# A change to a kernel

A Trainium2 kernel in raw Bass. Each change is traced through the code before it is run; then its result is given, and at the end why.

## The inputs

From the reference program:

~~~python
D_MODEL = 1024
BATCH = 1
SEQ = 2048
DEPTH = 1
D_MIX = D_MODEL
D_HYENA = D_MIX // 2
D_POOL = D_MIX - D_HYENA
HYENA_ORDER = 2
SHORT_CONV = 3
FILTER_EMB = 33
FILTER_HIDDEN = 64
FILTER_INNER = 2
DECAY_TARGET = 1e-2
FAST_DECAY_PCT = 0.3
SLOW_DECAY_PCT = 1.5
POOL_WINDOWS = (2, 4, 8, 16)
N_POOL_GROUPS = len(POOL_WINDOWS)
POOL_GROUP = D_POOL // N_POOL_GROUPS
D_HY_STREAMS = (HYENA_ORDER + 1) * D_HYENA
D_IN_PROJ = D_HY_STREAMS + D_HYENA + 2 * D_POOL
DEEPNORM_ALPHA = (2.0 * DEPTH) ** 0.25
DEEPNORM_BETA = (8.0 * DEPTH) ** -0.25
LN_EPS = 1e-5
kernel_name = "hybrid_hyena_pool_adaln_deepnorm_encoder"
_drawn_inputs = setup_inputs
def setup_inputs(seed: int = 0) -> dict:
    key = jax.random.key(seed)
    ks = jax.random.split(key, 21)
    f32 = jnp.float32
    def nrm(k, shape, scale):
        return jax.random.normal(k, shape, f32) * scale
    n = DEPTH
    return {
        "x": nrm(ks[0], (BATCH, SEQ, D_MODEL), 1.0),
        "c": nrm(ks[1], (BATCH, D_MODEL), 1.0),
        "w_ada": nrm(ks[2], (n, D_MODEL, 3 * D_MODEL), 0.5 * D_MODEL ** -0.5),
        "b_ada": nrm(ks[3], (n, 3 * D_MODEL), 0.02),
        "w_in": nrm(ks[4], (n, D_MODEL, D_IN_PROJ), D_MODEL ** -0.5),
        "b_in": nrm(ks[5], (n, D_IN_PROJ), 0.02),
        "conv_w": nrm(ks[6], (n, SHORT_CONV, D_HY_STREAMS), SHORT_CONV ** -0.5),
        "conv_b": nrm(ks[7], (n, D_HY_STREAMS), 0.02),
        "filt_w1": nrm(ks[8], (n, FILTER_EMB, FILTER_HIDDEN), FILTER_EMB ** -0.5),
        "filt_b1": nrm(ks[9], (n, FILTER_HIDDEN), 0.1),
        "filt_w_inner": nrm(ks[10], (n, FILTER_INNER, FILTER_HIDDEN, FILTER_HIDDEN), FILTER_HIDDEN ** -0.5),
        "filt_b_inner": nrm(ks[11], (n, FILTER_INNER, FILTER_HIDDEN), 0.1),
        "filt_w_out": nrm(ks[12], (n, FILTER_HIDDEN, HYENA_ORDER * 2 * D_HYENA),
                          FILTER_HIDDEN ** -0.5 * (SEQ / 8.0) ** -0.5),
        "filt_freq": 1.0 + nrm(ks[13], (n, FILTER_HIDDEN), 0.1),
        "hyena_bias": nrm(ks[14], (n, HYENA_ORDER, D_HYENA), 1.0),
        "pool_w": nrm(ks[15], (n, N_POOL_GROUPS, POOL_GROUP, POOL_GROUP), POOL_GROUP ** -0.5),
        "pool_scale": 1.0 + nrm(ks[16], (n, D_POOL), 0.1),
        "w_out": nrm(ks[17], (n, D_MIX, D_MODEL), D_MIX ** -0.5 * DEEPNORM_BETA),
        "b_out": nrm(ks[18], (n, D_MODEL), 0.02),
        "ln_g": 1.0 + nrm(ks[19], (n, D_MODEL), 0.05),
        "ln_b": nrm(ks[20], (n, D_MODEL), 0.02),
    }
def setup_inputs(seed=0):
    import zlib
    import numpy as np
    out = dict(_drawn_inputs(seed))
    spreads = {}
    factors = {'b_in': 3.832, 'pool_scale': 8.0, 'b_out': 8.0, 'ln_b': 2.95}
    for name, (base, spread) in spreads.items():
        noise = np.random.default_rng([zlib.crc32(name.encode()), seed]).standard_normal(out[name].shape)
        drawn = base * np.exp(spread * noise) if base else spread * noise
        out[name] = jnp.asarray(drawn.astype(out[name].dtype))
    for name, factor in factors.items():
        out[name] = (out[name] * factor).astype(out[name].dtype)
    return out
~~~

## The kernel

This version passes the check below. Parts that the changes do not touch are left out, as marked.

~~~python
from contextlib import ExitStack
import math
import numpy as np
import concourse.bass as bass
from concourse import mybir
F32 = mybir.dt.float32
F32R = mybir.dt.float32r
ALU = mybir.AluOpType
ACT = mybir.ActivationFunctionType
P = 128
D = 1024
L = 2048
DH = 512
NF = 2 * L
N1 = 32
KT = D // P
PROJ = 3 * DH + DH + 2 * DH
EMB, HID = 33, 64
GS = L // P
GF = NF // P
NPAIR = N1 // 2
CH = 512
# ... lines 23 to 35 left out
def shape_tables():
# ... lines 37 to 73 left out
    bands = (EMB - 1) // 2
# ... lines 75 to 83 left out
    for gi, win in enumerate(WINDOWS):
# ... lines 85 to 89 left out
    return {
        "t_w1f": w1f, "t_w1s": w1s, "t_iw1": iw1, "t_dft": dft,
        "t_f0": _hilo(f0, 2), "t_i0": _hilo(inv, 2), "t_z": z2,
# ... lines 93 to 99 left out
def f32(ap):
    return ap.bitcast(F32)
def plain(eng, sem, value):
    eng.wait_ge(sem, value)
def after(eng, sem, count):
    if not (isinstance(count, int) and count <= 0):
        eng.wait_ge(sem, count)
U = 4
# ... lines 108 to 118 left out
                    step(it, b - lag)
    it = 0
    while it < bodies:
        if it < first or it in peel:
            body(it)
            it += 1
            continue
        end = min([p for p in peel if p > it] + [bodies])
        with eng.Fori(it, end) as i:
            body(i)
        it = end
    body(bodies, max(lag for _, lag in steps))
class Scope:
    def __init__(self, nc, tag):
        self.nc, self.tag, self.ctx, self.semaphores = nc, tag, ExitStack(), []
    def __enter__(self):
        return self
    def __exit__(self, *a):
        self.ctx.__exit__(*a)
        if self.semaphores:
            self.nc.clear_and_free_semaphores(self.semaphores)
            self.nc.all_engine_barrier()
    def sb(self, name, shape, dt=F32):
        return self.ctx.enter_context(self.nc.sbuf_tensor(f"{self.tag}_{name}", shape, dt))
    def ps(self, name, shape):
        return self.ctx.enter_context(self.nc.psum_tensor(f"{self.tag}_{name}", shape, F32))
    def sem(self, name):
        self.semaphores.append(self.nc.alloc_semaphore(f"{self.tag}_{name}"))
        return self.semaphores[-1]
    def sems(self, name, n=2):
        return [self.sem(f"{name}{i}") for i in range(n)]
    def block(self):
        return self.ctx.enter_context(self.nc.Block())
def front(nc, t, hfil, wfil, tabs, scale1, shift, rows):
    MAGIC = 1.5 * 2.0 ** 23
    C1 = 6.28125
    C2 = 2 * math.pi - C1
    PI = 3.1415925
    HL = L // 2
    with Scope(nc, "net") as s:
        feat = s.sb("feat", [P, L])
        wl = s.sb("wl", [P, 3, P])
        cols = s.sb("cols", [P, 4])
        arg = s.sb("arg", [P, 2, HL])
        turn = s.sb("turn", [P, 2, HL])
        h = s.sb("h", [P, 2, HL])
        wa = s.sb("wa", [P, KT, 3 * D])
        acc = s.sb("acc", [P, 2 * D])
        wraw = s.sb("wraw", [P, 2, DH])
        c_in = s.sb("c_in", [P, KT])
        c_silu = s.sb("c_silu", [P, KT])
        b_cols = s.sb("b_cols", [P, 16])
        b_gate = s.sb("b_gate", [1, D])
        b_out = s.sb("b_out", [1, D])
        gate = s.sb("gate", [1, 2, D])
        ones = s.sb("ones", [P, 1])
        ps = s.ps("ps", [P, 4, CH])
        ps_cols = s.ps("ps_cols", [P, 16])
        ps_gate = s.ps("ps_gate", [P, 2, CH])
        zeroed, loaded, step, split_hi, split_lo, copied = (
            s.sem(n) for n in ("zeroed", "loaded", "step", "split_hi", "split_lo", "copied"))
        lin_done, arg_done, turn_done, fold_done, sin_done = (
# ... lines 181 to 203 stand in the diff
            sp.dma_start(rows, gate[:, :, :]).then_inc(rows_out, 16)
            sp.wait_ge(rows_out, 16)
            sp.wait_ge(copied, 16)
        @block.gpsimd
        def _(pool):
            nc.gpsimd.memset(wl[:, :, :], 0.0).then_inc(zeroed, 1)
            pool.wait_ge(zeroed, 1)
            nc.gpsimd.memset(f32(hfil[0:64, :, 64:128, :]), 0.0).then_inc(zeroed, 1)
            pool.wait_ge(zeroed, 2)
            nc.gpsimd.memset(f32(hfil[64:128, :, 0:64, :]), 0.0).then_inc(zeroed, 1)
            pool.wait_ge(zeroed, 3)
            nc.gpsimd.memset(ones[:, :], 1.0).then_inc(zeroed, 1)
        @block.tensor
        def _(pe):
            def layer_product(layer):
                src, k = (feat, 2 * EMB) if layer == 0 else (h[:, :, :].rearrange("p a b -> p (a b)"), P)
                for a in range(2):
                    if layer:
                        pe.wait_ge(sin_done[a], layer)
                    for c in range(2 * a, 2 * a + 2):
                        mm = nc.tensor.matmul(ps[:, c, :], wl[0:k, layer, :], src[0:k, c * CH:(c + 1) * CH],
                                              start=True, stop=True)
                    mm.then_inc(lin_done[a], 1)
            def gate_product(q):
                pe.wait_ge(g_in[q], 16)
                for k in range(KT):
# ... lines 230 to 248 stand in the diff
                dve.wait_ge(w_in[k], 16)
                if k == 0:
                    dve.wait_ge(silu_done, 1)
                    nc.vector.tensor_scalar(acc[:, :], wa[:, 0, 0:2 * D], c_silu[:, 0:1], None,
                                            ALU.mult).then_inc(acc_done, 1)
                else:
                    dve.wait_ge(acc_done, k)
                    nc.vector.scalar_tensor_tensor(out=acc[:, :], in0=wa[:, k, 0:2 * D], scalar=c_silu[:, k:k + 1],
                                                   in1=acc[:, :], op0=ALU.mult, op1=ALU.add).then_inc(acc_done, 1)
            n = 0
            for layer in range(3):
                for a in range(2):
                    dve.wait_ge(lin_done[a], layer + 1)
                    if layer:
# ... lines 263 to 268 stand in the diff
                        nc.vector.scalar_tensor_tensor(out=arg[:, a, :], in0=turn[:, a, :], scalar=-c,
                                                       in1=arg[:, a, :], op0=ALU.mult, op1=ALU.add).then_inc(step, 1)
                        n += 1
# ... lines 272 to 283 stand in the diff
                nc.vector.tensor_tensor(hfil[hs, 1, hs, :], h[hs, :, :].rearrange("p a (c g) -> p (a c) g", g=GF),
# ... lines 285 to 291 stand in the diff
                                           op0=ALU.add, op1=ALU.add).then_inc(cols_done, 1)
            nc.vector.tensor_tensor(gate[:, 0, :], ps_gate[0:1, :, :].rearrange("p a b -> p (a b)"), b_gate[:, :],
                                    ALU.add).then_inc(gate_done, 1)
            dve.wait_ge(gate_done, 1)
# ... lines 296 to 317 stand in the diff
                    act.wait_ge(arg_done[a], layer + 1)
                    nc.scalar.activation(turn[:, a, :], arg[:, a, :], ACT.Copy, scale=1.0 / (2 * math.pi),
                                         bias=MAGIC).then_inc(turn_done[a], 1)
                    act.wait_ge(turn_done[a], 2 * layer + 1)
                    nc.scalar.activation(turn[:, a, :], turn[:, a, :], ACT.Copy, bias=-MAGIC).then_inc(turn_done[a], 1)
                for a in range(2):
                    act.wait_ge(fold_done[a], layer + 1)
                    nc.scalar.activation(h[:, a, :], arg[:, a, :], ACT.Sin).then_inc(sin_done[a], 1)
                if layer == 1:
                    act.wait_ge(wraw_in, 32)
                    nc.scalar.activation(wfil[:, 0, :, :], wraw[:, :, :], ACT.Copy).then_inc(whi_done, 1)
            for a in range(2):
                act.wait_ge(sin_done[a], 3)
            for half in range(2):
                hs = slice(64 * half, 64 * half + 64)
                nc.scalar.activation(hfil[hs, 0, hs, :], h[hs, :, :].rearrange("p a (c g) -> p (a c) g", g=GF),
                                     ACT.Copy).then_inc(split_hi, 1)
def filter_stage1(nc, t, tabs, hfil, wfil, xf):
    with Scope(nc, "fs1") as s:
        e0 = s.sb("e0", [1, P])
        hs_ = [s.sb(f"hs{b}", [P, 2, P], F32R) for b in range(2)]
        tab = [s.sb(f"tab{b}", [P, 2, P], F32R) for b in range(4)]
        dec = [s.sb(f"dec{b}", [P, DH]) for b in range(4)]
        kf = [s.sb(f"k{b}", [P, 2, DH]) for b in range(2)]
        bias = kf[1]
        khi = [s.sb(f"khi{b}", [P, 2, DH], F32R) for b in range(2)]
        klo = [s.sb(f"klo{b}", [P, 2, DH], F32R) for b in range(2)]
        gen_ps = [s.ps(f"gen{b}", [P, 2, CH]) for b in range(2)]
        s1_ps = [s.ps(f"s1{b}", [P, 2, CH]) for b in range(2)]
        loaded, copied, e0_set = (s.sem(n) for n in ("loaded", "copied", "e0_set"))
        dec_in, tab_in = (s.sems(n, 4) for n in ("dec_in", "tab_in"))
        hs_ready, gen_done, k_done, hi_done, lo_done, s1_done, evac_done = (
            s.sems(n) for n in ("hs_ready", "gen_done", "k_done", "hi_done", "lo_done", "s1_done", "evac_done"))
        block = s.block()
        @block.sync
        def _(sp):
            sp.dma_start(bias[0:1, :, :], t["hyena_bias"][0:1, :, :]).then_inc(loaded, 16)
            def load(it, b):
                slot, used = at(it, b, 4)
                two, used2 = at(it, b - 4, 2)
                if not (isinstance(it, int) and it == 0):
                    after(sp, k_done[two], used2 + 1)
                    after(sp, s1_done[two], used2 + 1)
                    sp.wait_ge(copied, 16)
                sp.dma_start(dec[slot][:, :], t["t_decay"][4 * it + b, :, :]).then_inc(dec_in[slot], 16)
                sp.dma_start(f32(tab[slot][:, :, :]), tabs["w1f"][4 * it + b, :, :, :]).then_inc(tab_in[slot], 16)
                if isinstance(it, int) and U * it + b == FIRST_TABS - 1:
                    sp.dma_start(tabs["w1f"][FIRST_TABS:], t["t_w1f"][FIRST_TABS:]).then_inc(copied, 16)
            pipeline(sp, GF, [(load, 0)])
            for n in ("dft", "f0", "i0"):
                sp.dma_start(tabs[n], t["t_" + n]).then_inc(copied, 16)
            sp.wait_ge(copied, 64)
        @block.gpsimd
        def _(pool):
            nc.gpsimd.memset(e0[:, :], 0.0).then_inc(e0_set, 1)
            pool.wait_ge(e0_set, 1)
            nc.gpsimd.memset(e0[:, 0:1], 1.0).then_inc(e0_set, 1)
            pool.wait_ge(e0_set, 2)
            for n in range(GF):
                after(pool, gen_done[n % 2], n // 2)
                nc.gpsimd.tensor_copy(hs_[n % 2][:, :, :], hfil[:, :, :, n]).then_inc(hs_ready[n % 2], 1)
        @block.tensor
        def _(pe):
            def gen(it, b):
# ... lines 382 to 385 left out
                for o in range(2):
                    mm = mm3(nc, gen_ps[r][:, o, :], (hs_[r][:, 0, :], hs_[r][:, 1, :]),
                             (wfil[:, 0, o, :], wfil[:, 1, o, :]), True, not first)
# ... lines 389 to 402 left out
            pe.wait_ge(loaded, 16)
# ... lines 404 to 406 left out
        def _(dve):
# ... lines 408 to 416 left out
            def low(it, b):
# ... lines 418 to 420 left out
                nc.vector.tensor_tensor(klo[r][:, :, :], kf[r][:, :, :], f32(khi[r][:, :, :]),
                                        ALU.subtract).then_inc(lo_done[r], 1)
            pipeline(dve, GF, [(window, 0), (low, 1)])
        @block.scalar
        def _(act):
# ... lines 426 to 430 left out
            def evac(it, b):
                r, used = at(it, b, 2)
                act.wait_ge(s1_done[r], used + 1)
                plain(act, loaded, 16)
                nc.scalar.activation(xf[:, :, 4 * it + b, :], s1_ps[r][:, :, :], ACT.Copy).then_inc(evac_done[r], 1)
            act.wait_ge(loaded, 16)
            pipeline(act, GF, [(high, 0), (evac, 2)])
class Dft:
# ... lines 439 to 442 left out
    def load(self, eng, tabs, sem):
        eng.dma_start(f32(self.fwd0[:, :, :, :]), tabs["f0"][:, :, :, :]).then_inc(sem, 16)
        eng.dma_start(f32(self.gen[:, :, :, :]), tabs["dft"][:, :, :, :]).then_inc(sem, 16)
        eng.dma_start(f32(self.inv0[:, :, :, :]), tabs["i0"][:, :, :, :]).then_inc(sem, 16)
# ... lines 447 to 459 left out
def filter_stage2(nc, tabs, xf, kfreq):
    with Scope(nc, "fs2") as s:
# ... lines 462 to 467 left out
        tabs_in = s.sem("tabs_in")
# ... lines 469 to 520 left out
        def _(dve):
            def low(it, b):
# ... lines 523 to 526 left out
                nc.vector.tensor_tensor(alo[r4][:, :, :], a[r4][:, :, :], f32(ahi[r4][:, :, :]),
                                        ALU.subtract).then_inc(lo_done[r4], 1)
# ... lines 529 to 534 left out
def project(nc, t, tabs, scale1, shift, uhi, ulo, vx, g2, yp):
    with Scope(nc, "prj") as s:
        ws = [s.sb(f"ws{b}", [P, KT, P]) for b in range(2)]
        whi = [s.sb(f"whi{b}", [P, KT, P], F32R) for b in range(2)]
        wlo = [s.sb(f"wlo{b}", [P, KT, P], F32R) for b in range(2)]
# ... lines 540 to 556 left out
        xs = [cv[b][:, 0:L].rearrange("p (j d) -> p j d", d=D) for b in range(2)]
        xs.append(st[:, :, :].rearrange("p (j e) c -> p j (e c)", j=2))
        eye_in = s.sem("eye_in")
        x_in = s.sems("x_in", 3)
        xt_done, u_done, uhi_done, ulo_done = (s.sems(n, 4) for n in ("xt_done", "u_done", "uhi_done", "ulo_done"))
        consts, copied, pad_set, pwhi_done, pwlo_done = (
            s.sem(n) for n in ("consts", "copied", "pad_set", "pwhi_done", "pwlo_done"))
        w_in, whi_done, wlo_done, conv_step, conv_done, prj_last, bcol_set = (
            s.sems(n) for n in ("w_in", "whi_done", "wlo_done", "conv_step", "conv_done", "prj_last", "bcol_set"))
        prj_done, bank_read, tr_done, tr_read = (s.sems(n, 4) for n in ("prj_done", "bank_read", "tr_done", "tr_read"))
        st_stored, g2_done, g2_stored, pool_step, phi_done, plo_done, mix_done, yp_part, yp_stored = (
            s.sem(n) for n in ("st_stored", "g2_done", "g2_stored", "pool_step",
                               "phi_done", "plo_done", "mix_done", "yp_part", "yp_stored"))
        block = s.block()
        wsrc = t["w_in"][0, :, :].rearrange("(k p) n -> p k n", p=P)
        stf = st[:, :, :].rearrange("p g c -> p (g c)")
        @block.sync
        def _(sp):
            def load(it, b, tile):
                after(sp, wlo_done[b], it)
                sp.dma_start(ws[b][:, :, :], wsrc[:, :, bass.ds(tile * P, P)]).then_inc(w_in[b], 16)
            def copy_tables(g):
                for n in ("w1s", "iw1"):
                    src = t["t_" + n]
                    sp.dma_start(tabs[n][g, :, :, :, :], src[g, :, :, :, :]).then_inc(copied, 16)
# ... lines 582 to 597 left out
            with nc.allow_non_contiguous_dma(reason="columns of small vectors"):
# ... lines 599 to 641 left out
        def _(pool):
# ... lines 643 to 645 left out
            def low_weights(it, b):
                pool.wait_ge(whi_done[b], it + 1)
                nc.gpsimd.tensor_tensor(wlo[b][:, :, :], ws[b][:, :, :], f32(whi[b][:, :, :]),
                                        ALU.subtract).then_inc(wlo_done[b], 1)
            low_weights(0, 0)
            low_weights(0, 1)
            for tc in range(4):
                for k in range(1, KT, 2):
                    j, use = k % 4, 2 * tc + k // 4
                    pool.wait_ge(uhi_done[j], use + 1)
                    nc.gpsimd.tensor_tensor(ulo[:, k, tc * CH:(tc + 1) * CH], ut[j][:, :],
                                            f32(uhi[:, k, tc * CH:(tc + 1) * CH]), ALU.subtract).then_inc(ulo_done[j], 1)
            for it in range(1, 12):
                for b in range(2):
                    pool.wait_ge(w_in[b], 16 * it + 16)
                    after(pool, prj_last[b], it)
                    nc.gpsimd.tensor_copy(whi[b][:, :, :], ws[b][:, :, :]).then_inc(whi_done[b], 1)
                    low_weights(it, b)
        @block.tensor
        def _(pe):
            def turn_x(tc):
                for h in (2 * tc, 2 * tc + 1):
                    pe.wait_ge(x_in[h % 3], 16 * (h // 3) + 16)
                for k in range(KT):
# ... lines 670 to 675 left out
            def proj_chunk(it, b, c):
                if c == 0:
                    pe.wait_ge(wlo_done[b], it + 1)
                after(pe, bank_read[c], 2 * it + b)
                for k in range(KT):
                    mm = mm3(nc, pp[c][:, :], (whi[b][:, k, :], wlo[b][:, k, :]),
                             (uhi[:, k, c * CH:(c + 1) * CH], ulo[:, k, c * CH:(c + 1) * CH]), k == 0, k == KT - 1)
# ... lines 683 to 686 left out
            def turn(it, b):
                pe.wait_ge(conv_done[b], it + 1)
                src = cv[b][:, 0:L].rearrange("p (c g) -> p g c", g=GS)
                for j in range(4):
                    after(pe, tr_read[j], 2 * it + b)
                    for i in range(4):
                        mm = nc.tensor.transpose(px[j][:, i * P:(i + 1) * P], src[:, 4 * j + i, :], eye[:, :])
# ... lines 694 to 730 left out
        def _(act):
# ... lines 732 to 758 left out
            def high_u(tc):
                for k in range(KT):
# ... lines 761 to 772 left out
            for b in range(2):
                act.wait_ge(w_in[b], 16)
                nc.scalar.activation(whi[b][:, :, :], ws[b][:, :, :], ACT.Copy).then_inc(whi_done[b], 1)
# ... lines 776 to 821 left out
        def _(dve):
            def conv(it, b, n, tile, dst):
                for c in range(4):
                    dve.wait_ge(bank_read[c], n + 1)
                nc.vector.tensor_scalar(dst[:, 0:L], row[:, PAD - 1:PAD - 1 + L], cw[:, 0, bass.ds(tile, 1)],
                                        cb[:, bass.ds(tile, 1)], ALU.mult, ALU.add).then_inc(conv_step[b], 1)
                dve.wait_ge(conv_step[b], 2 * it + 1)
                nc.vector.scalar_tensor_tensor(out=dst[:, 0:L], in0=row[:, PAD:PAD + L], scalar=cw[:, 1, bass.ds(tile, 1)],
                                               in1=dst[:, 0:L], op0=ALU.mult, op1=ALU.add).then_inc(conv_step[b], 1)
                dve.wait_ge(conv_step[b], 2 * it + 2)
                nc.vector.scalar_tensor_tensor(out=dst[:, 0:L], in0=row[:, PAD + 1:PAD + 1 + L],
                                               scalar=cw[:, 2, bass.ds(tile, 1)], in1=dst[:, 0:L],
                                               op0=ALU.mult, op1=ALU.add).then_inc(conv_done[b], 1)
            for tc in range(4):
                for k in range(KT + 1):
                    if k < KT:
# ... lines 838 to 842 left out
                    if k % 2:
                        j, use = (k - 1) % 4, 2 * tc + (k - 1) // 4
                        dve.wait_ge(uhi_done[j], use + 1)
                        nc.vector.tensor_tensor(ulo[:, k - 1, tc * CH:(tc + 1) * CH], ut[j][:, :],
                                                f32(uhi[:, k - 1, tc * CH:(tc + 1) * CH]),
                                                ALU.subtract).then_inc(ulo_done[j], 1)
            dve.wait_ge(pwhi_done, 1)
            nc.vector.tensor_tensor(pwhl[:, 1, :, :], pw[:, :, :], f32(pwhl[:, 0, :, :]), ALU.subtract).then_inc(pwlo_done, 1)
# ... lines 851 to 875 left out
            for i, win in enumerate(WINDOWS):
# ... lines 877 to 881 left out
                src, n, k = row, 1, 0
# ... lines 883 to 885 left out
                while n < win:
                    dst = bufs[(levels - k) % 2]
                    width = L + win - 2 * n
                    dve.wait_ge(pool_step, step)
                    nc.vector.tensor_tensor(dst[:, lo_edge:lo_edge + width], src[:, lo_edge:lo_edge + width],
                                            src[:, lo_edge + n:lo_edge + n + width], ALU.add).then_inc(pool_step, 1)
                    step += 1
                    src, n, k = dst, 2 * n, k + 1
                dve.wait_ge(pool_step, step)
                nc.vector.tensor_tensor(src[:, lo_edge:lo_edge + h], src[:, lo_edge:lo_edge + h],
                                        edge[:, i, 0, 0:h], ALU.mult).then_inc(pool_step, 1)
                step += 1
                if h > 1:
                    e = lo_edge + L
                    nc.vector.tensor_tensor(src[:, e - h + 1:e], src[:, e - h + 1:e],
# ... lines 901 to 903 left out
                nc.vector.scalar_tensor_tensor(out=bufs[0][:, 0:L], in0=src[:, lo_edge:lo_edge + L], scalar=1.0 / win,
                                               in1=row[:, PAD:PAD + L], op0=ALU.mult, op1=ALU.subtract
# ... lines 906 to 908 left out
                def low_pooled(c):
                    dve.wait_ge(phi_done, 4 * i + c + 1)
                    nc.vector.tensor_tensor(phl[c % 2][:, 1, :], bufs[0][:, c * CH:(c + 1) * CH],
                                            f32(phl[c % 2][:, 0, :]), ALU.subtract).then_inc(plo_done, 1)
# ... lines 913 to 922 left out
def signal_stage1(nc, vx, tabs, dft, x):
    with Scope(nc, "ss1") as s:
# ... lines 925 to 929 left out
        tabs_in = s.sem("tabs_in")
# ... lines 931 to 964 left out
                r4, used4 = at(it, b, 4)
                act.wait_ge(z_in[r4], 16 * used4 + 16)
                after(act, mm_done[r], used)
                nc.scalar.activation(zhi[r][:, :], z[r4][:, :], ACT.Copy).then_inc(hi_done[r], 1)
            def evac(it, b):
                r, used = at(it, b, 2)
                act.wait_ge(mm_done[r], used + 1)
                plain(act, z_in[0], 16)
                nc.scalar.activation(x[:, 0, 4 * it + b, :], ps[r][:, 0, :], ACT.Copy).then_inc(out0[r], 1)
            pipeline(act, GS, [(high, 0), (evac, 1)])
        @block.vector
        def _(dve):
            def low(it, b):
                r, used = at(it, b, 2)
                r4, _ = at(it, b, 4)
                dve.wait_ge(hi_done[r], used + 1)
                after(dve, mm_done[r], used)
                nc.vector.tensor_tensor(zlo[r][:, :], z[r4][:, :], f32(zhi[r][:, :]),
                                        ALU.subtract).then_inc(lo_done[r], 1)
            def evac(it, b):
                r, used = at(it, b, 2)
                dve.wait_ge(mm_done[r], used + 1)
                nc.vector.tensor_copy(x[:, 1, 4 * it + b, :], ps[r][:, 1, :]).then_inc(out1[r], 1)
            pipeline(dve, GS, [(low, 0), (evac, 1)])
def spectrum_product(nc, tag, dft, x, kfreq, prefetch=()):
    with Scope(nc, tag) as s:
        a = [s.sb(f"a{b}", [P, 2, DH]) for b in range(2)]
        ahi = [s.sb(f"ahi{b}", [P, 2, DH], F32R) for b in range(2)]
        alo = [s.sb(f"alo{b}", [P, 2, DH], F32R) for b in range(2)]
        kf = [s.sb(f"kf{b}", [P, 2, DH]) for b in range(2)]
        by_re = [s.sb(f"by_re{b}", [P, 2, DH]) for b in range(2)]
        by_im = [s.sb(f"by_im{b}", [P, 2, DH]) for b in range(2)]
        y = [s.sb(f"y{b}", [P, 2, DH]) for b in range(2)]
        yhi = [s.sb(f"yhi{b}", [P, 2, DH], F32R) for b in range(2)]
        ylo = [s.sb(f"ylo{b}", [P, 2, DH], F32R) for b in range(2)]
        out = [s.sb(f"out{b}", [P, 2, DH]) for b in range(2)]
        real = s.sb("real", [1, 2, DH])
        u_ps = [s.ps(f"u{b}", [P, 2, CH]) for b in range(2)]
        b_ps = [s.ps(f"b{b}", [P, 2, CH]) for b in range(2)]
        real_bins, fetched = s.sem("real_bins"), s.sem("fetched")
        a_in, k_in, ahi_done, alo_done, u_done, mul_done, y_done, yhi_done, ylo_done, b_done, out_done, stored = (
            s.sems(n) for n in ("a_in", "k_in", "ahi_done", "alo_done", "u_done", "mul_done", "y_done", "yhi_done",
                                "ylo_done", "b_done", "out_done", "stored"))
        block = s.block()
        def rows(q, i):
            slot = 2 * q + i
            r = slot % 16
            return x[8 * r:8 * r + 8, slot // 16, :, :]
        @block.sync
        def _(sp):
            def load(q):
                b, it = q % 2, q // 2
                after(sp, alo_done[b], it)
                for i in range(2):
                    sp.dma_start(a[b][:, i, :], rows(q, i)).then_inc(a_in[b], 16)
                after(sp, mul_done[b], 2 * it)
                sp.dma_start(kf[b][:, :, :], kfreq[q, :, :, :]).then_inc(k_in[b], 16)
            def store(q):
                sp.wait_ge(out_done[q % 2], q // 2 + 1)
                for i in range(2):
                    sp.dma_start(rows(q, i), out[q % 2][:, i, :]).then_inc(stored[q % 2], 16)
            load(0)
# ... lines 1027 to 1035 stand in the diff
                store(q)
            for b in range(2):
                sp.wait_ge(stored[b], 16 * NPAIR)
            if prefetch:
                sp.wait_ge(fetched, 16 * len(prefetch))
        @block.gpsimd
        def _(pool):
            for q in range(NPAIR):
                r, used = q % 2, q // 2
                pool.wait_ge(mul_done[r], 2 * used + 2)
                after(pool, ylo_done[r], used)
                nc.gpsimd.tensor_tensor(y[r][:, 0, :], by_re[r][:, 0, :], by_im[r][:, 1, :],
                                        ALU.subtract).then_inc(y_done[r], 1)
                nc.gpsimd.tensor_tensor(y[r][:, 1, :], by_re[r][:, 1, :], by_im[r][:, 0, :],
                                        ALU.add).then_inc(y_done[r], 1)
        @block.tensor
        def _(pe):
            def first(it, b):
                return isinstance(it, int) and U * it + b == 0
            def fwd(it, b):
                r, used = at(it, b, 2)
                pe.wait_ge(alo_done[r], used + 1)
                after(pe, mul_done[r], 2 * used)
                dft.passes(nc, u_ps[r], ahi[r], alo[r], False, first(it, b)).then_inc(u_done[r], 1)
            def inv(it, b):
                r, used = at(it, b, 2)
                pe.wait_ge(ylo_done[r], used + 1)
                after(pe, out_done[r], used)
                dft.passes(nc, b_ps[r], yhi[r], ylo[r], True, first(it, b)).then_inc(b_done[r], 1)
            pipeline(pe, NPAIR, [(fwd, 0), (inv, 2)])
        @block.scalar
        def _(act):
            def ahigh(it, b):
                r, used = at(it, b, 2)
                act.wait_ge(a_in[r], 32 * used + 32)
                after(act, u_done[r], used)
                nc.scalar.activation(ahi[r][:, :, :], a[r][:, :, :], ACT.Copy).then_inc(ahi_done[r], 1)
            def yhigh(it, b):
                r, used = at(it, b, 2)
                act.wait_ge(y_done[r], 2 * used + 2)
                if isinstance(it, int) and U * it + b == 0:
                    act.wait_ge(real_bins, 2)
                after(act, b_done[r], used)
                nc.scalar.activation(yhi[r][:, :, :], y[r][:, :, :], ACT.Copy).then_inc(yhi_done[r], 1)
            def evac(it, b):
                r, used = at(it, b, 2)
                act.wait_ge(b_done[r], used + 1)
                after(act, stored[r], 32 * used)
                nc.scalar.activation(out[r][:, :, :], b_ps[r][:, :, :], ACT.Copy).then_inc(out_done[r], 1)
            pipeline(act, NPAIR, [(evac, 5), (yhigh, 3), (ahigh, 0)])
        @block.vector
        def _(dve):
            def alow(it, b):
                r, used = at(it, b, 2)
                dve.wait_ge(ahi_done[r], used + 1)
                after(dve, u_done[r], used)
                nc.vector.tensor_tensor(alo[r][:, :, :], a[r][:, :, :], f32(ahi[r][:, :, :]),
                                        ALU.subtract).then_inc(alo_done[r], 1)
            def ylow(it, b):
                r, used = at(it, b, 2)
                dve.wait_ge(yhi_done[r], used + 1)
                after(dve, b_done[r], used)
                nc.vector.tensor_tensor(ylo[r][:, :, :], y[r][:, :, :], f32(yhi[r][:, :, :]),
                                        ALU.subtract).then_inc(ylo_done[r], 1)
# ... lines 1100 to 1117 left out
def between_orders(nc, vx, tabs, x):
    with Scope(nc, "mid") as s:
# ... lines 1120 to 1144 left out
        def _(pool):
            for g in range(GS):
# ... lines 1147 to 1149 left out
                nc.gpsimd.tensor_tensor(xlo[r][:, :, :], x[:, :, g, :], f32(xhi[r][:, :, :]),
                                        ALU.subtract).then_inc(xlo_done[r], 1)
# ... lines 1152 to 1195 left out
        def _(dve):
# ... lines 1197 to 1202 left out
            def zlow(it, b):
# ... lines 1204 to 1206 left out
                nc.vector.tensor_tensor(zlo[r][:, :], z[r][:, :], f32(zhi[r][:, :]),
                                        ALU.subtract).then_inc(zlo_done[r], 1)
# ... lines 1209 to 1213 left out
def last_inverse(nc, t, tabs, x, rows, ya, whl):
    with Scope(nc, "fin") as s:
# ... lines 1216 to 1218 left out
        wf = [s.sb(f"wf{b}", [P, D]) for b in range(2)]
        gate = s.sb("gate", [P, D])
# ... lines 1221 to 1224 left out
        eye_in, gate_in = s.sem("eye_in"), s.sem("gate_in")
        z_done, tr_done = s.sems("z_done"), s.sems("tr_done")
        tab_in = s.sems("tab_in", 4)
        hi_done, lo_done, mm_done, y_done, w_in, w_scaled, whi_done, wlo_done = (
            s.sems(n) for n in ("hi_done", "lo_done", "mm_done", "y_done", "w_in", "w_scaled", "whi_done", "wlo_done"))
# ... lines 1230 to 1262 left out
        def _(act):
# ... lines 1264 to 1276 left out
            def whigh(it, b):
                if b % 2 == 1:
# ... lines 1279 to 1282 left out
                    nc.scalar.activation(whl[:, 0, 2 * k + r, :], wf[r][:, :], ACT.Copy).then_inc(whi_done[r], 1)
# ... lines 1284 to 1286 left out
        def _(pool):
            def load(k):
                pool.dma_start(wf[k % 2][:, :], t["w_out"][0, k * P:(k + 1) * P, :]).then_inc(w_in[k % 2], 16)
            load(0)
            load(1)
            for k in range(KT):
                r = k % 2
                pool.wait_ge(whi_done[r], k // 2 + 1)
                nc.gpsimd.tensor_tensor(whl[:, 1, k, :], wf[r][:, :], f32(whl[:, 0, k, :]),
                                        ALU.subtract).then_inc(wlo_done[r], 1)
                if k + 2 < KT:
                    pool.wait_ge(wlo_done[r], k // 2 + 1)
                    load(k + 2)
        @block.vector
        def _(dve):
            def low(it, b):
# ... lines 1303 to 1305 left out
                nc.vector.tensor_tensor(xlo[r][:, :, :], x[:, :, 4 * it + b, :], f32(xhi[r][:, :, :]),
                                        ALU.subtract).then_inc(lo_done[r], 1)
# ... lines 1308 to 1312 left out
            def wscale(it, b):
                if b % 2 == 1:
                    r = (b % U) // 2
                    k = it + b // U
                    dve.wait_ge(w_in[r], 16 * k + 16)
# ... lines 1318 to 1320 left out
def output_norm(nc, t, ya, yp, whl, gate_bias, out):
    with Scope(nc, "out") as s:
        yb = s.sb("yb", [P, 4, L])
        yhi = [s.sb(f"yhi{b}", [P, KT, P], F32R) for b in range(2)]
        ylo = [s.sb(f"ylo{b}", [P, KT, P], F32R) for b in range(2)]
        x = [s.sb(f"x{b}", [P, D]) for b in range(2)]
        res = [s.sb(f"res{b}", [P, D]) for b in range(2)]
        o = [s.sb(f"o{b}", [P, D]) for b in range(2)]
        ln_g = s.sb("ln_g", [P, D])
        ln_b = s.sb("ln_b", [P, D])
# ... lines 1331 to 1335 left out
        consts, eps_set = s.sem("consts"), s.sem("eps_set")
        yb_in = s.sems("yb_in", 4)
        x_in, hi_done, lo_done, mm_done, step, sum_done, var_done, root_done, norm_done, scaled, o_done, stored = (
            s.sems(n) for n in ("x_in", "hi_done", "lo_done", "mm_done", "step", "sum_done", "var_done",
# ... lines 1340 to 1342 left out
        def _(sp):
            for c in range(4):
                cols = slice(c * CH, (c + 1) * CH)
                sp.dma_start(yb[:, :, cols], yp[:, :, cols].rearrange("k p t -> p k t")).then_inc(yb_in[c], 16)
            def load(it, b):
                r, used = at(it, b, 2)
                after(sp, sum_done[r], used)
                row = P * (U * it + b)
                src = t["x"][0, row:row + P, :] if isinstance(it, int) else t["x"][0, bass.ds(row, P), :]
                sp.dma_start(x[r][:, :], src).then_inc(x_in[r], 16)
            def store(it, b):
# ... lines 1354 to 1356 left out
                dst = out[0, row:row + P, :] if isinstance(it, int) else out[0, bass.ds(row, P), :]
                sp.dma_start(dst, o[r][:, :]).then_inc(stored[r], 16)
# ... lines 1359 to 1362 left out
        def _(pe):
            def unit(it, b):
                r, used = at(it, b, 2)
                pe.wait_ge(lo_done[r], used + 1)
                after(pe, sum_done[r], used)
                for h in range(2):
                    cols = slice(h * CH, (h + 1) * CH)
                    for k in range(KT):
                        mm = mm3(nc, ps[r][:, h, :], (yhi[r][:, k, :], ylo[r][:, k, :]),
                                 (whl[:, 0, k, cols], whl[:, 1, k, cols]), k == 0, k == KT - 1)
# ... lines 1373 to 1375 left out
        def _(act):
            act.dma_start(ln_g[:, :], t["ln_g"][0, :].partition_broadcast(P)).then_inc(consts, 16)
            act.dma_start(ln_b[:, :], t["ln_b"][0, :].partition_broadcast(P)).then_inc(consts, 16)
            def high(it, b):
                r, used = at(it, b, 2)
                cols = bass.ds(P * (U * it + b), P)
# ... lines 1382 to 1388 left out
                nc.scalar.activation(yhi[r][:, 0:4, :], ya[:, :, cols], ACT.Copy)
                nc.scalar.activation(yhi[r][:, 4:8, :], yb[:, :, cols], ACT.Copy).then_inc(hi_done[r], 1)
# ... lines 1391 to 1409 left out
        def _(dve):
            def low(it, b):
                r, used = at(it, b, 2)
                cols = bass.ds(P * (U * it + b), P)
                dve.wait_ge(hi_done[r], used + 1)
                after(dve, mm_done[r], used)
                nc.vector.tensor_tensor(ylo[r][:, 0:4, :], ya[:, :, cols], f32(yhi[r][:, 0:4, :]), ALU.subtract)
                nc.vector.tensor_tensor(ylo[r][:, 4:8, :], yb[:, :, cols],
                                        f32(yhi[r][:, 4:8, :]), ALU.subtract).then_inc(lo_done[r], 1)
            def norm(it, b):
# ... lines 1420 to 1430 left out
                nc.vector.scalar_tensor_tensor(out=res[r][:, :], in0=x[r][:, :], scalar=ALPHA,
                                               in1=ps[r][:, :, :].rearrange("p a b -> p (a b)"),
                                               op0=ALU.mult, op1=ALU.add).then_inc(sum_done[r], 1)
                dve.wait_ge(sum_done[r], used + 1)
# ... lines 1435 to 1447 left out
                nc.vector.tensor_scalar(res[r][:, :], res[r][:, :], mv[r][:, 0:1], sm[r][:, 3:4],
                                        ALU.subtract, ALU.mult).then_inc(norm_done[r], 1)
            pipeline(dve, GS, [(norm, 2), (low, 0)])
def encoder_layer(nc, t, out):
# ... lines 1452 to 1457 left out
    rows = scratch("rows", [2, D])
    tabs = {n: scratch("own_" + n, list(t["t_" + n].shape)) for n in ("w1f", "w1s", "iw1", "dft", "f0", "i0")}
    with Scope(nc, "all") as s:
        scale1 = s.sb("scale1", [P, KT])
        shift = s.sb("shift", [P, KT])
        with Scope(nc, "flt") as f:
            with (nc.sbuf_tensor("hfil", [P, 2, P, GF], F32R, side="right") as hfil,
                  nc.sbuf_tensor("wfil", [P, 2, 2, DH], F32R, side="right") as wfil):
                front(nc, t, hfil, wfil, tabs, scale1, shift, rows)
                xf = f.sb("xf", [P, 2, GF, DH])
                filter_stage1(nc, t, tabs, hfil, wfil, xf)
            filter_stage2(nc, tabs, xf, kfreq)
        with Scope(nc, "u") as u:
            uhi = u.sb("uhi", [P, KT, L], F32R)
            ulo = u.sb("ulo", [P, KT, L], F32R)
# ... lines 1473 to 1480 left out
        with (nc.sbuf_tensor("ya", [P, 4, L], F32, side="right") as ya,
              nc.sbuf_tensor("gate_bias", [P, D], F32, side="right") as gate_bias):
            spectrum_product(nc, "sp1", dft, x, kfreq[1],
                             prefetch=[(ya[:, k, :], g2[k, :, :]) for k in range(4)]
                             + [(gate_bias[:, :], rows[1, :].partition_broadcast(P))])
            spec.ctx.close()
            with nc.sbuf_tensor("whl", [P, 2, KT, D], F32R, side="right") as whl:
# ... lines 1488 to 1490 left out
_INS = ["x", "c", "w_ada", "b_ada", "w_in", "b_in", "conv_w", "conv_b", "filt_w1", "filt_b1", "filt_w_inner",
        "filt_b_inner", "filt_w_out", "filt_freq", "hyena_bias", "pool_w", "pool_scale", "w_out", "b_out",
        "ln_g", "ln_b"]
def kernel(**inputs):
# ... lines 1495 to 1504 left out
    out = nc.dram_tensor("out_0", (1, L, D), _mybir.dt.float32, kind="ExternalOutput").ap()
# ... lines 1506 to 1508 left out
~~~

## The check

Each version is built for the chip and then run in the instruction-level simulator with its race detector on. The run must end, and the outputs must be finite and agree with the reference within bounds. A version can fail by a data race, a semaphore race, a deadlock, NaN or inf, wrong values, a read of memory that it has not written, or a refusal by the build. The simulator fills memory that was never written with NaN and refuses most reads of bytes that still belong to an earlier tile.

## Change 1, to the kernel above

~~~diff
--- before.py
+++ after.py
@@ -181,23 +181,38 @@
             s.sems(n) for n in ("lin_done", "arg_done", "turn_done", "fold_done", "sin_done"))
         w_in, g_in = s.sems("w_in", KT), s.sems("g_in")
         wraw_in, whi_done, wlo_done = (s.sem(n) for n in ("wraw_in", "whi_done", "wlo_done"))
-        c_loaded, silu_done, acc_done, sum_done, cols_done, gate_done, prod_done, rows_out = (
-            s.sem(n) for n in ("c_loaded", "silu_done", "acc_done", "sum_done", "cols_done",
+        c_loaded, b_loaded, silu_done, acc_done, sum_done, cols_done, gate_done, prod_done, rows_out = (
+            s.sem(n) for n in ("c_loaded", "b_loaded", "silu_done", "acc_done", "sum_done", "cols_done",
                                "gate_done", "prod_done", "rows_out"))
         block = s.block()
         psf = ps[:, :, :].rearrange("p (a c) b -> p a (c b)", a=2)
         @block.sync
         def _(sp):
+            sp.dma_start(feat[0:2 * EMB, :], t["t_z"][:, :]).then_inc(loaded, 16)
+            with nc.allow_non_contiguous_dma(reason="columns of small vectors"):
+                for half in range(2):
+                    hs = slice(64 * half, 64 * half + 64)
+                    for c, src in ((0, t["filt_b1"]), (3, t["filt_freq"])):
+                        sp.dma_start(cols[hs, c:c + 1], src.rearrange("o p -> p o")).then_inc(loaded, 16)
+                    sp.dma_start(cols[hs, 1:3], t["filt_b_inner"][0, :, :].rearrange("i p -> p i")).then_inc(loaded, 16)
+            sp.wait_ge(zeroed, 1)
+            for half in range(2):
+                hs = slice(64 * half, 64 * half + 64)
+                sp.dma_start(wl[EMB * half:EMB * half + EMB, 0, hs], t["filt_w1"][0, :, :]).then_inc(loaded, 16)
+                sp.dma_start(wl[hs, 1:3, hs], t["filt_w_inner"][0, :, :, :].rearrange("i a b -> a i b")).then_inc(loaded, 16)
+            for k in range(KT):
+                sp.dma_start(wa[:, k, 0:2 * D], t["w_ada"][0, k * P:(k + 1) * P, 0:2 * D]).then_inc(w_in[k], 16)
+            osrc = t["filt_w_out"][0, :, :].rearrange("f (o r d) -> f o r d", o=2, r=2)
+            for r in range(2):
+                sp.dma_start(wraw[64 * r:64 * r + 64, :, :], osrc[:, :, r, :]).then_inc(wraw_in, 16)
             wsrc = t["w_ada"][0, :, :].rearrange("(k p) n -> p k n", p=P)
             for q in range(2):
                 cols_q = slice(2 * D + q * CH, 2 * D + (q + 1) * CH)
                 sp.dma_start(wa[:, :, cols_q], wsrc[:, :, cols_q]).then_inc(g_in[q], 16)
-            for k in range(KT):
-                sp.dma_start(wa[:, k, 0:2 * D], t["w_ada"][0, k * P:(k + 1) * P, 0:2 * D]).then_inc(w_in[k], 16)
-                if k == 3:
-                    osrc = t["filt_w_out"][0, :, :].rearrange("f (o r d) -> f o r d", o=2, r=2)
-                    for r in range(2):
-                        sp.dma_start(wraw[64 * r:64 * r + 64, :, :], osrc[:, :, r, :]).then_inc(wraw_in, 16)
+            with nc.allow_non_contiguous_dma(reason="columns of small vectors"):
+                sp.dma_start(b_cols[:, :], t["b_ada"][0, 0:2 * D].rearrange("(k p) -> p k", p=P)).then_inc(b_loaded, 16)
+            sp.dma_start(b_gate[:, :], t["b_ada"][:, 2 * D:3 * D]).then_inc(b_loaded, 16)
+            sp.dma_start(b_out[:, :], t["b_out"]).then_inc(b_loaded, 16)
             sp.dma_start(tabs["w1f"][0:FIRST_TABS], t["t_w1f"][0:FIRST_TABS]).then_inc(copied, 16)
             sp.wait_ge(prod_done, 1)
             sp.wait_ge(gate_done, 1)
@@ -230,19 +245,19 @@
                     mm = nc.tensor.matmul(ps_gate[0:1, q, :], c_silu[:, k:k + 1],
                                           wa[:, k, 2 * D + q * CH:2 * D + (q + 1) * CH], start=k == 0, stop=k == KT - 1)
                 mm.then_inc(sum_done, 1)
-            pe.wait_ge(loaded, 15 * 16)
+            pe.wait_ge(loaded, 11 * 16)
             layer_product(0)
+            layer_product(1)
+            layer_product(2)
             pe.wait_ge(silu_done, 1)
             gate_product(0)
-            layer_product(1)
-            gate_product(1)
-            layer_product(2)
             pe.wait_ge(zeroed, 4)
             pe.wait_ge(acc_done, KT)
             for j in range(16):
                 mm = nc.tensor.matmul(ps_cols[:, j:j + 1], acc[:, j * P:(j + 1) * P], ones[:, :], start=True, stop=True,
                                       skip_group_check=True)
             mm.then_inc(sum_done, 1)
+            gate_product(1)
         @block.vector
         def _(dve):
             def weigh(k):
@@ -263,6 +278,7 @@
                         dve.wait_ge(sin_done[a], layer)
                     nc.vector.tensor_scalar(arg[:, a, :], psf[:, a, :], cols[:, layer:layer + 1], cols[:, 3:4],
                                             ALU.add, ALU.mult).then_inc(arg_done[a], 1)
+                weigh(3 * layer)
                 for a in range(2):
                     dve.wait_ge(turn_done[a], 2 * layer + 2)
                     for c in (C1, C2):
@@ -272,12 +288,8 @@
                         dve.wait_ge(step, n)
                     nc.vector.tensor_scalar(arg[:, a, :], arg[:, a, :], PI, -PI, ALU.min,
                                             ALU.max).then_inc(fold_done[a], 1)
-                if layer:
-                    for k in range(3 * layer - 3, 3 * layer):
-                        weigh(k)
-            dve.wait_ge(whi_done, 1)
-            nc.vector.tensor_tensor(wfil[:, 1, :, :], wraw[:, :, :], f32(wfil[:, 0, :, :]),
-                                    ALU.subtract).then_inc(wlo_done, 1)
+                for k in range(3 * layer + 1, min(3 * layer + 3, KT)):
+                    weigh(k)
             for half in range(2):
                 hs = slice(64 * half, 64 * half + 64)
                 dve.wait_ge(split_hi, half + 1)
@@ -285,7 +297,11 @@
                                         f32(hfil[hs, 0, hs, :]), ALU.subtract).then_inc(split_lo, 1)
             for k in range(6, KT):
                 weigh(k)
+            dve.wait_ge(whi_done, 1)
+            nc.vector.tensor_tensor(wfil[:, 1, :, :], wraw[:, :, :], f32(wfil[:, 0, :, :]),
+                                    ALU.subtract).then_inc(wlo_done, 1)
             dve.wait_ge(wlo_done, 1)
+            dve.wait_ge(b_loaded, 48)
             dve.wait_ge(sum_done, 3)
             nc.vector.tensor_tensor(shift[:, :], ps_cols[:, 0:8], b_cols[:, 0:8], ALU.add).then_inc(cols_done, 1)
             nc.vector.scalar_tensor_tensor(out=scale1[:, :], in0=ps_cols[:, 8:16], scalar=1.0, in1=b_cols[:, 8:16],
@@ -296,22 +312,9 @@
             nc.vector.tensor_tensor(gate[:, 1, :], b_out[:, :], gate[:, 0, :], ALU.mult).then_inc(prod_done, 1)
         @block.scalar
         def _(act):
-            act.dma_start(feat[0:2 * EMB, :], t["t_z"][:, :]).then_inc(loaded, 16)
             with nc.allow_non_contiguous_dma(reason="columns of small vectors"):
                 act.dma_start(c_in[:, :], t["c"].rearrange("o (k p) -> p (o k)", p=P)).then_inc(c_loaded, 16)
-                act.dma_start(b_cols[:, :], t["b_ada"][0, 0:2 * D].rearrange("(k p) -> p k", p=P)).then_inc(c_loaded, 16)
-            act.wait_ge(zeroed, 1)
-            for half in range(2):
-                hs = slice(64 * half, 64 * half + 64)
-                act.dma_start(wl[EMB * half:EMB * half + EMB, 0, hs], t["filt_w1"][0, :, :]).then_inc(loaded, 16)
-                for i in range(2):
-                    act.dma_start(wl[hs, 1 + i, hs], t["filt_w_inner"][0, i, :, :]).then_inc(loaded, 16)
-                for c, src in enumerate((t["filt_b1"][0, :], t["filt_b_inner"][0, 0, :],
-                                         t["filt_b_inner"][0, 1, :], t["filt_freq"][0, :])):
-                    act.dma_start(cols[hs, c:c + 1], src.rearrange("(p o) -> p o", o=1)).then_inc(loaded, 16)
-            act.dma_start(b_gate[:, :], t["b_ada"][:, 2 * D:3 * D]).then_inc(c_loaded, 16)
-            act.dma_start(b_out[:, :], t["b_out"]).then_inc(c_loaded, 16)
-            act.wait_ge(c_loaded, 64)
+            act.wait_ge(c_loaded, 16)
             nc.scalar.activation(c_silu[:, :], c_in[:, :], ACT.Silu).then_inc(silu_done, 1)
             for layer in range(3):
                 for a in range(2):
@@ -1027,9 +1030,9 @@
             load(1)
             for q in range(2, NPAIR):
                 load(q)
-                if q == 3:
-                    for dst, src in prefetch:
-                        sp.dma_start(dst, src).then_inc(fetched, 16)
+                if q % 2 and q // 2 <= len(prefetch):
+                    dst, src = prefetch[q // 2 - 1]
+                    sp.dma_start(dst, src).then_inc(fetched, 16)
                 if q >= 5:
                     store(q - 5)
             for q in range(NPAIR - 5, NPAIR):
~~~

### Trace

1. The hunks in order.
 - Front, sync queue: takes over `feat`, `cols` and `wl` loads from the scalar queue (`loaded`), then `wa[:, k, 0:2*D]` (`w_in[k]`), `wraw` (`wraw_in`), gate columns (`g_in[q]`), and `b_cols`, `b_gate`, `b_out` on the new `b_loaded`.
 - Tensor: `loaded` threshold 15*16 becomes 11*16; layer products run together, `gate_product(0)` follows them, `gate_product(1)` goes last.
 - Vector, first part: `weigh(3 * layer)` added after the `arg` step.
 - Vector, second part: the weighing under `if layer:` and the `wfil` subtraction are removed; `for k in range(3 * layer + 1, min(3 * layer + 3, KT))` added.
 - Vector, third part: the `wfil` subtraction reappears after the context loop `for k in range(6, KT)`; wait `b_loaded, 48` added.
 - Scalar: loads removed; `c_loaded` threshold is 16.
 - `spectrum_product`: prefetch spread over odd `q`.

2. Does `loaded` reach exactly 11*16? `feat` gives 1. Each half gives `cols` 0, `cols` 3 and `cols` 1:3, so 6 for both. Each half gives `wl` layer 0 and `wl` 1:3, so 4. The sum is 11, or 176, and `pe.wait_ge(loaded, 11 * 16)` needs all of them. The vector engine reads `cols` only after `lin_done[a]`, which the tensor engine raises after that wait.

3. Are the new load shapes legal? `cols[hs, 1:3]` is [64, 2], and "i p -> p i" of the [2, 64] source is [64, 2], inside the non-contiguous allowance. `wl[hs, 1:3, hs]` is [64, 2, 64], and "i a b -> a i b" gives [64, 2, 64] with a contiguous last dimension. Partition is dim 0 on the SBUF side. The `wl` loads stand behind `sp.wait_ge(zeroed, 1)`, and the first `zeroed` increment belongs to the `wl` memset.

4. Did the scalar removal lose an ordering? `act.wait_ge(zeroed, 1)` left with the `wl` loads and moved with them. `c_loaded` now has one increment of 16, from `c_in`, the only buffer Silu reads. `b_cols`, `b_gate` and `b_out` give 48, and `dve.wait_ge(b_loaded, 48)` precedes the first read, in `shift`. These pieces hold.

5. Tensor engine: `sum_done` is raised by `gate_product(0)`, the column matmuls and `gate_product(1)`, total 3, as `dve.wait_ge(sum_done, 3)` expects. The `ones` column is covered by `zeroed, 4`. The column matmuls read `acc` after `pe.wait_ge(acc_done, KT)`, that is, 8.

6. The weighing, by hand. `weigh(k)` for k=0 writes `acc` after `silu_done`; for k>0 it waits `acc_done >= k`, reads and rewrites `acc`, and increments `acc_done`.
 - layer 0: `weigh(0)`, then range(1, 3): 1, 2. `acc_done` reaches 3.
 - layer 1: `weigh(3)`, then range(4, 6): 4, 5. `acc_done` reaches 6.
 - layer 2: `weigh(6)`, then range(7, min(9, 8)) = range(7, 8): 7. `acc_done` reaches 8.
 All eight rows are therefore already accumulated when the layer loop ends.

7. Is the old tail loop gone? In the hunk headed `-285,7 +297,11`, the lines `for k in range(6, KT):` and `weigh(k)` carry no minus sign; they are context and remain. Before the change the loop supplied rows 0 to 5 in layers 1 and 2, and the tail supplied 6 and 7. Now the tail runs `weigh(6)` and `weigh(7)` a second time, taking `acc_done` to 9 and 10.

8. What orders the repeated writes against other accesses to `acc`?
 - The tensor engine passes `acc_done >= 8` after the first `weigh(7)`, then reads `acc[:, j * P:(j + 1) * P]` for j = 0 to 15. The second `weigh(6)` waits only on `w_in[6]` and `acc_done >= 6`, both already met. The vector waits between are `split_hi` 1 and 2, which the scalar engine raises after `sin_done[a]` 3. None depends on the column matmuls, whose only increment is `sum_done`, waited on by the vector engine later. So the reads and the two rewrites are unordered.
 - On the vector engine itself, the second `weigh(7)` waits `acc_done >= 7`, met long before, and directly follows the second `weigh(6)`, whose output it reads and whose increment to 9 nobody awaits. The Trainium skill's VectorE page says the drain between vector operations does not make a same-engine read-after-write safe without a semaphore. This second pair is unordered too.

9. Apart from ordering, would the numbers hold? Rows 6 and 7 of the `w_ada` product would be counted twice if the repeats finished before the tensor engine read, making `shift` and `scale1` wrong. If the reads won, values could be right. The value damage depends on the schedule; the missing order does not.

10. Could the run stop earlier by deadlock? `weigh(0)` needs `silu_done`, which the scalar engine raises before its layer loop, and `w_in[0]`, issued on sync after `zeroed` 1 only. `weigh(3 * layer)` sits between `arg_done` and the `turn_done` wait; the scalar engine needs only `arg_done` for `turn_done`, so no cycle forms. The `wfil` subtraction waits `whi_done`, raised at layer 1 after `wraw_in` 32. Sync waits `prod_done` only after issuing every load. Nothing blocks.

11. Prefetch: for `len(prefetch)` = 5, odd q = 3, 5, 7, 9, 11 give q // 2 = 1 to 5 and items 0 to 4; q = 13 gives 6, skipped. All five raise `fetched` to 80, equal to `16 * len(prefetch)`. An empty list gives no issue, since q // 2 is at least 1. Sound.

12. Weighing: the surviving tail loop re-executes `weigh(6)` and `weigh(7)`. This leaves unordered accesses to `acc`, inside the vector engine and against the tensor engine, on every schedule and in the first phase of the kernel. Doubled contributions would be a later symptom, found only when outputs are compared. The race detector is expected to stop the run first, with a data race on `acc`.

Verdict before the run: it fails with a data race (chance of passing: 3 in 100).

### Result

The version failed with a data race.

~~~text
RaceCondition: Single-core race (core 0)
READ(net_acc) without proper synchronization with prior op WRITE(net_acc) which is DVE instruction #32, but this READ is only synchronized with DVE instructions through #31.
Prior Instruction I-227 : DVE TensorScalarPtr wait:S[net_acc_done]>=7 out=[dt.float32@net_acc_set:[[2048, 128], [1, 2048]]] in=[dt.float32@net_wa_set+21504:[[24576, 128], [1, 2048]], dt.float32@net_c_silu_set+7:[[8, 128], [1, 1]], dt.float32@net_acc_set:[[2048, 128], [1, 2048]]] op0=AluOpType.mult reverse0=False op1=AluOpType.add reverse1=False apply_transpose=False is_tensor_scalar_addr=False is_scalar_tensor_tensor=True is_tensor_tensor_scan=False negate_second_output=False  update:S[net_acc_done]++1
Current Instruction I-234 : DVE TensorScalarPtr wait:S[net_acc_done]>=6 out=[dt.float32@net_acc_set:[[2048, 128], [1, 2048]]] in=[dt.float32@net_wa_set+18432:[[24576, 128], [1, 2048]], dt.float32@net_c_silu_set+6:[[8, 128], [1, 1]], dt.float32@net_acc_set:[[2048, 128], [1, 2048]]] op0=AluOpType.mult reverse0=False op1=AluOpType.add reverse1=False apply_transpose=False is_tensor_scalar_addr=False is_scalar_tensor_tensor=True is_tensor_tensor_scan=False negate_second_output=False  update:S[net_acc_done]++1
~~~

## Trying a fix

Step 7 found the surviving tail loop. Prior I-227, waiting `net_acc_done`>=7, is the first `weigh(7)`; current I-234, waiting >=6, is the repeated `weigh(6)`. It reads `net_acc` synchronized only through DVE #31, not #32. Removing the repeats also protects the column matmuls' reads and the sum.

~~~diff
--- before.py
+++ after.py
@@ -296,6 +296,4 @@
                 nc.vector.tensor_tensor(hfil[hs, 1, hs, :], h[hs, :, :].rearrange("p a (c g) -> p (a c) g", g=GF),
                                         f32(hfil[hs, 0, hs, :]), ALU.subtract).then_inc(split_lo, 1)
-            for k in range(6, KT):
-                weigh(k)
             dve.wait_ge(whi_done, 1)
             nc.vector.tensor_tensor(wfil[:, 1, :, :], wraw[:, :, :], f32(wfil[:, 0, :, :]),
~~~

The layer loop alone now weighs rows 0 to 7 once, in order, each `acc_done` wait covering the write before it. The count ends at 8, exactly what the tensor engine awaits, and nothing rewrites `acc` afterwards. No wait needs 9 or 10, so no deadlock is added. The remaining risk is a second fault in the moved loads or the prefetch that the early stop hid; `loaded`, `b_loaded` and `fetched` recount correctly, so that risk looks small. Chance of passing: 93 in 100.

The patched version passed the check.

The pass confirms that without the tail loop no race remains and the values agree, as the forecast expected; the patched version was not run on a chip. The patch cures the fault: each row is added once. It adds no wait and gives up neither an overlap nor a part of the change, since rows 6 and 7 stay in the layer loop. Keeping the tail loop and ending the layer loop's weighing at row 5 would also add each row once, but no run tested that. The moved loads and the prefetch passed together, and no run tested them alone.

## Why change 1 failed

Rule: a same-engine read after write on VectorE needs a wait or an explicit drain between the two, and a wait on a count reached before the write gives no such order. The message reports that such synchronization is missing, and the Trainium skill's VectorE page agrees that the drain between vector operations does not supply it, though it measured one intervening operation as enough and two `split_lo` operations stand between this pair.

Before the change the loops shared no row, so `acc_done` stood at exactly `k` when `weigh(k)` began, and each wait covered the write before it.

A chip could be harmed too (not run): the second `weigh(6)` and `weigh(7)` are adjacent, and the tensor engine, released at 8, reads `acc` unordered with rewrites that double count two rows.

The trace in hindsight. The verdict before the run was right. Step 7 decided it, by noticing that the tail loop is context and survives, and step 6 supplied the counts. Both hold.

Step 8 was incomplete: it named the second `weigh(6)` against the second `weigh(7)`, and the tensor reads, but not the reported pair, the first `weigh(7)` against the second `weigh(6)`. It did give the deciding fact, that the latter waits only for 6, which is already met.

The pass of the patched version agrees with steps 2, 10 and 11 on the load count, the absence of a deadlock and the prefetch.

To carry over. When accumulation steps are moved into another loop, list the index set of every loop that still calls the step, context lines included; a repeated index waits on a semaphore value already passed, which does not order it behind the later steps.
